# A change to a kernel

A Trainium2 kernel in raw Bass. Each change is traced through the code before it is run; then its result is given, and at the end why.

## The inputs

From the reference program:

~~~python
D_MODEL = 1024
BATCH = 1
SEQ = 256
DEPTH = 2
DEC_BATCH = 1
DEC_SEQ = 1024
PAST_LEN = 256
GRID_W = 64
N_HEADS = 16
HEAD_DIM = D_MODEL // N_HEADS
WIN_H = 8
WIN_W = 16
Q_BW = WIN_W
KEY_BW = 2 * WIN_W
CTX_QBLOCK = 128
D_FF = ((8 * D_MODEL // 3 + 255) // 256) * 256
N_BANDS = 16
PE_DIM = 1 + 2 * N_BANDS
FILT_W = 64
MOD_SHIFT = 0.05
DECAY_MIN = math.log(1e2) / 1.5
DECAY_MAX = math.log(1e2) / 0.3
N_HY = (DEPTH + 1) // 2
N_NA = DEPTH // 2
ALPHA = (2 * DEPTH) ** 0.25
BETA = (8 * DEPTH) ** -0.25
LN_EPS = 1e-5
kernel_name = "hyena_natten_deepnorm_dit_step"
_drawn_inputs = setup_inputs
def setup_inputs(seed: int = 0) -> dict:
    key = jax.random.key(seed)
    ks = iter(jax.random.split(key, 40))
    f32 = jnp.float32
    def nrm(shape, scale):
        return jax.random.normal(next(ks), shape, f32) * scale
    D = D_MODEL
    return {
        "x_prompt": nrm((BATCH, SEQ, D), 1.0),
        "x_sample": nrm((DEC_BATCH, DEC_SEQ, D), 1.0),
        "cache_k": nrm((DEC_BATCH, N_NA, N_HEADS, PAST_LEN, HEAD_DIM), 1.0),
        "cache_v": nrm((DEC_BATCH, N_NA, N_HEADS, PAST_LEN, HEAD_DIM), 1.0),
        "c": nrm((DEC_BATCH, D), 1.0),
        "c_ctx": nrm((D,), 1.0),
        "ada_w": nrm((DEPTH, D, 6 * D), 0.5 * D ** -0.5),
        "ada_b": nrm((DEPTH, 6 * D), 0.02),
        "ln1_g": 1.0 + nrm((DEPTH, D), 0.02),
        "ln1_b": nrm((DEPTH, D), 0.02),
        "ln2_g": 1.0 + nrm((DEPTH, D), 0.02),
        "ln2_b": nrm((DEPTH, D), 0.02),
        "ffn_w_in": nrm((DEPTH, D, 2 * D_FF), D ** -0.5),
        "ffn_w_out": nrm((DEPTH, D_FF, D), BETA * D_FF ** -0.5),
        "hy_w_in": nrm((N_HY, D, 3 * D), D ** -0.5),
        "hy_sconv_w": nrm((N_HY, 3, 3 * D), 3 ** -0.5),
        "hy_sconv_b": nrm((N_HY, 3 * D), 0.02),
        "hy_pe_w1": nrm((N_HY, PE_DIM, FILT_W), PE_DIM ** -0.5),
        "hy_pe_b1": nrm((N_HY, FILT_W), 0.02),
        "hy_pe_w2": nrm((N_HY, FILT_W, FILT_W), FILT_W ** -0.5),
        "hy_pe_b2": nrm((N_HY, FILT_W), 0.02),
        "hy_pe_w3": nrm((N_HY, FILT_W, 2 * D), FILT_W ** -0.5),
        "hy_sin_freq": 1.0 + nrm((N_HY, 2, FILT_W), 0.1),
        "hy_decay": jax.random.uniform(next(ks), (N_HY, 2 * D), f32, DECAY_MIN, DECAY_MAX),
        "hy_bias": nrm((N_HY, D), 1.0),
        "hy_w_out": nrm((N_HY, D, D), BETA * D ** -0.5),
        "na_w_qkv": nrm((N_NA, D, 3 * D), D ** -0.5),
        "na_rpb": nrm((N_NA, N_HEADS, 2 * WIN_H - 1, 2 * WIN_W - 1), 0.1),
        "na_w_out": nrm((N_NA, D, D), BETA * D ** -0.5),
    }
def setup_inputs(seed=0):
    import zlib
    import numpy as np
    out = dict(_drawn_inputs(seed))
    spreads = {}
    factors = {'cache_k': 8.0, 'cache_v': 7.547, 'na_rpb': 64.0}
    for name, (base, spread) in spreads.items():
        noise = np.random.default_rng([zlib.crc32(name.encode()), seed]).standard_normal(out[name].shape)
        drawn = base * np.exp(spread * noise) if base else spread * noise
        out[name] = __import__('jax').numpy.asarray(drawn.astype(out[name].dtype))
    for name, factor in factors.items():
        out[name] = (out[name] * factor).astype(out[name].dtype)
    return out
~~~

## The kernel

This version passes the check below. Parts that the changes do not touch are left out, as marked.

~~~python
import concourse.bass as bass
from concourse import mybir
from collections import namedtuple
from contextlib import ExitStack
import math
import numpy as np
F32 = mybir.dt.float32
F32R = mybir.dt.float32r
BF16 = mybir.dt.bfloat16
ALU = mybir.AluOpType
ACT = mybir.ActivationFunctionType
AX = mybir.AxisListType
D = 1024
KT = D // 128
LS, LP = 1024, 256
TOK = LS + LP
CHUNKS = ((0, 512), (512, 1024), (1024, TOK))
# ... lines 18 to 20 left out
NH, HD = 16, 64
# ... lines 22 to 24 left out
FILT, PE_DIM = 64, 33
TWO_PI_HI = 6.28125
TWO_PI_LO = 2 * math.pi - TWO_PI_HI
MAGIC = 12582912.0
MASKED = -1e30
RPB_H, RPB_W = 23, 63
BANDS = (0, 8, 24, 32)
# ... lines 32 to 37 stand in the diff
    with ctx:
        names = [0]
        def sb(name, shape, dt=F32, where=ctx):
            names[0] += 1
            return where.enter_context(nc.sbuf_tensor(f"{name}_{names[0]}", shape, dt))
        def sem(name, where=ctx):
            names[0] += 1
            if where is ctx:
                return ctx.enter_context(nc.semaphore(f"{name}_{names[0]}"))
            handle = nc.alloc_semaphore(f"{name}_{names[0]}")
            stage_sems.append(handle)
            return handle
# ... lines 50 to 58 left out
        ident = sb("ident", [128, 128])
        meanw = sb("meanw", [128, 128])
        par = sb("par", [128, 268])
# ... lines 62 to 64 left out
        adab = par[:, 168:268]
        mod = sb("mod", [128, 100, 2])
        silc = sb("silc", [128, 8, 2])
# ... lines 68 to 70 left out
        base_a = (nc.sbuf_base + 31) // 32 * 32
        a_h = sb("a_hi", [128, KT, TOK], F32R)
        a_l = sb("a_lo", [128, KT, TOK], F32R)
        base_w = (nc.sbuf_base + 31) // 32 * 32
        raw = sb("w_raw", [128, 2, 1024])
# ... lines 76 to 79 left out
        spec = dram("spec", (10, 128, 2, D))
# ... lines 81 to 89 left out
        w_hi, w_split, w_used = sem("w_hi"), sem("w_split"), sem("w_used")
# ... lines 91 to 93 left out
        def load_entry(sp, c, src, i=None, n=0, width=1024):
            if c >= 2:
                sp.wait_ge(w_split, at(c - 1, i, n))
            sp.dma_start(raw[:, c % 2, 0:width], src).then_inc(w_loaded[c % 2], 16)
# ... lines 98 to 105 left out
        def split_lo(pool, c, i=None, n=0, width=1024):
            s = c % 2
            pool.wait_ge(w_hi, at(c + 1, i, n))
            pool.tensor_tensor(wl[:, s, 0:width], raw[:, s, 0:width], wh[:, s, 0:width].bitcast(F32),
                               ALU.subtract).then_inc(w_split, 1)
# ... lines 111 to 118 left out
        def wsrc(w):
            return t["w_all"][w, :, :]
        def blocked(ap):
            return ap.rearrange("p (j r c) -> p r j c", j=4, c=16)
        def modulation(dve, done, layer, sc, sh, ln):
            m0 = layer * 48
            scale, shift = mod[:, m0 + sc * 8:m0 + sc * 8 + 8, :], mod[:, m0 + sh * 8:m0 + sh * 8 + 8, :]
            dve.tensor_scalar(aff[:, 0, :, :], scale, 1.0, None, ALU.add).then_inc(done, 1)
# ... lines 127 to 129 left out
            else:
                g = ln_p[:, ln, :].unsqueeze(2).to_broadcast([128, 8, 2])
                b = ln_p[:, ln + 1, :].unsqueeze(2).to_broadcast([128, 8, 2])
                dve.tensor_tensor(aff[:, 1, :, :], aff[:, 0, :, :], b, ALU.mult).then_inc(done, 1)
                dve.wait_ge(done, 2)
                dve.tensor_tensor(aff[:, 1, :, :], aff[:, 1, :, :], shift, ALU.add).then_inc(done, 1)
                dve.tensor_tensor(aff[:, 0, :, :], aff[:, 0, :, :], g, ALU.mult).then_inc(done, 1)
                dve.tensor_scalar(axs[:, :, :], ln_p[:, ln:ln + 2, :], ALPHA, None, ALU.mult).then_inc(done, 1)
# ... lines 138 to 140 left out
        with stage() as st:
# ... lines 142 to 144 left out
            def place(name, at_byte, shape, dt=F32):
                return nc.alloc_sbuf_tensor_at(f"{name}_f", shape, dt, offset=at_byte).ap()
            X0, X1, REST = base, base + 40960, base + 81920
            pq_h = [place(f"pq_hi{b}", (X0, base_a)[b], [128, 10, 2, 256], F32R) for b in range(2)]
            pq_l = [place(f"pq_lo{b}", (X0, base_a)[b] + 20480, [128, 10, 2, 256], F32R) for b in range(2)]
# ... lines 150 to 171 stand in the diff
            acc_a = place("ada_acc", REST + 18432, [128, 24, 2])
            tail = [place(f"t_tail{b}", base_a + 40960 * b, [128, 10, D]) for b in range(2)]
# ... lines 174 to 190 stand in the diff
                                 "a_in", "cb_in", "cb_ok", "ad_ok")]
# ... lines 192 to 198 stand in the diff
                return pg[1][:, g % 2 * 512:g % 2 * 512 + 512]
            def basis_part(j, hl):
                return bas[j // 5][:, j % 5, hl, :]
# ... lines 202 to 206 left out
            def basis_width(j):
                return 1024 if j < 8 else 256
            def xk(k, hl):
                return xs[k // 4][:, k % 4, hl, :]
            def x_done(eng, k):
                eng.wait_ge((xl_p, xl_v)[k % 2], k // 2 + 1)
# ... lines 213 to 240 stand in the diff
                    q, j = s // 10, s % 10
# ... lines 242 to 248 stand in the diff
                            load_x(k)
                    if 32 <= s <= 35:
                        sp.wait_ge(dft, s)
                        load_x(s - 28)
# ... lines 253 to 271 stand in the diff
                    for cc in range(2):
                        for role in range(3):
                            j = 3 * cc + role
                            load_entry(sp, ei + 2 + j, wsrc(i * 6 + (ei + 2 + j)), i, 6)
# ... lines 276 to 289 left out
            def _(pool):
                pool.memset(meanw[:, :], 1.0 / D)
                pool.memset(eps[:, :], EPS)
                def basis_lo(j):
                    w = basis_width(j)
                    pool.wait_ge(w_hi, j + 1)
                    pool.tensor_tensor(basis_part(j, 1)[:, 0:w], raw[:, j % 2, 0:w], basis_part(j, 0)[:, 0:w].bitcast(F32),
                                       ALU.subtract).then_inc(w_split, 1)
                def pq_low(g):
# ... lines 299 to 313 stand in the diff
                            pq_low(g)
                def x_low(k):
                    pool.wait_ge(xm_ok, k + 1)
                    pool.tensor_tensor(xk(k, 1), xr[k // 4][:, k % 4, 1, :], xk(k, 0).bitcast(F32),
                                       ALU.subtract).then_inc(xl_p, 1)
# ... lines 319 to 325 left out
            @block.scalar
            def _(act):
# ... lines 328 to 349 stand in the diff
                def odd_half(s):
# ... lines 351 to 357 stand in the diff
                    act.wait_ge(x_in[k], 16)
                    if k >= 4:
                        act.wait_ge(dft, 28 + k)
                    for p, (p0, p1) in enumerate(PARTS):
# ... lines 362 to 389 stand in the diff
                        window(g)
                        if g % 10:
# ... lines 392 to 400 left out
                def high(i, cc, r):
                    b0, b1, src = TR[r]
                    act.wait_ge(tr, 1 + i * 6 + (3 * cc + r + 1))
# ... lines 404 to 411 stand in the diff
                            j = 3 * cc + role
                            if role == 2:
# ... lines 414 to 417 left out
                            if role == 0:
                                act.wait_ge(tr, 1 + i * 6 + 3 * cc)
                                dst = za
                            elif role == 1:
                                act.wait_ge(x0_out, 1 + i * 32 + 16 * cc)
                                dst = zb
                            else:
                                act.wait_ge(s_out, i * 32 + (16 * cc + 16))
                                act.wait_ge(fold, i * 2 + (cc + 1))
                                dst = zb
                            tile = conv_p[:, i * 6 + j:i * 6 + j + 1, :]
                            act.activation(dst[:, :], pg[j % 2][:, 0:TOK], ACT.Identity,
                                           scale=tile[:, 0, 1:2], bias=tile[:, 0, 3:4]).then_inc(z_ok, 1)
                        high(i, cc, 2)
# ... lines 432 to 457 stand in the diff
                def generate(g):
# ... lines 459 to 482 stand in the diff
                    r = xr[k // 4][:, k % 4, 1, :]
                    for p, (p0, p1) in enumerate(PARTS):
                        ins = dve.tensor_scalar(r[:, p0:p1], r[:, p0:p1], aff[:, 0, k, p:p + 1], aff[:, 1, k, p:p + 1],
                                                ALU.mult, ALU.add)
                    ins.then_inc(xm_ok, 1)
                    if k % 2:
                        dve.wait_ge(xm_ok, k + 1)
                        dve.tensor_tensor(xk(k, 1), r, xk(k, 0).bitcast(F32), ALU.subtract).then_inc(xl_v, 1)
                for g in range(10):
                    generate(g)
                for s in range(40):
# ... lines 494 to 503 stand in the diff
                    if q == 3:
                        for k in X_AFTER.get(j, ()):
                            x_low(k)
                def low(i, cc, r):
                    b0, b1, src = TR[r]
                    dve.wait_ge(th_ok, i * 6 + (3 * cc + r + 1))
                    cs = slice(i * 256 + 128 * cc, i * 256 + 128 * cc + 128)
                    dve.tensor_tensor(t_l[:, b0:b1, cs], src[:, 0:128 * (b1 - b0)].rearrange("p (b c) -> p b c", c=128),
                                      t_h[:, b0:b1, cs].bitcast(F32), ALU.subtract).then_inc(tl_ok, 1)
                def ada_rows(tiles):
                    for n in tiles:
                        if n == 0:
                            dve.wait_ge(cb_ok, 1)
                        dve.wait_ge(a_in[n % 2], 16 * (n // 2) + 16)
                        for q in range(2):
                            if n or q:
                                dve.wait_ge(ad_ok, 2 * n + q)
                            dve.tensor_tensor_reduce(out=junk, in0=awr[n % 2], in1=cb[:, q, :].rearrange("p (a k) -> p a k", k=128),
                                                     scale=1.0, scalar=0.0, op0=ALU.mult, op1=ALU.add,
                                                     accum_out=acc_a[:, n, q:q + 1]).then_inc(ad_ok, 1)
                for i in range(4):
                    for cc in range(2):
                        for role in range(3):
# ... lines 527 to 536 left out
                            ins.then_inc(cst, 1)
                            dve.wait_ge(cst, i * 6 + (j + 1))
                            for n, (p0, p1) in enumerate(PARTS):
                                ins = dve.scalar_tensor_tensor(z[:, p0:p1 - 1], src[:, p0 + 1:p1], w[:, 0, 2:3],
                                                               z[:, p0:p1 - 1], ALU.mult, ALU.add)
                            ins.then_inc(conv, 1)
                            if role == 1:
                                dve.wait_ge(conv, 1 + i * 6 + (j + 1))
                                dve.tensor_tensor(zb[:, :], zb[:, :], za[:, :], ALU.mult).then_inc(s_ok, 1)
                                dve.wait_ge(s_ok, i * 2 + (cc + 1))
                                for p0, p1 in PARTS:
# ... lines 548 to 550 left out
                                    ins = dve.tensor_tensor(za[:, p0 + h:p1], zb[:, p0:p0 + h], back, ALU.subtract)
                                ins.then_inc(fold, 1)
# ... lines 553 to 557 left out
                        if i == 3 and cc == 0:
                            dve.wait_ge(ad_ok, 48)
                            dve.tensor_tensor(mod[:, 16:40, :], acc_a[:, :, :],
# ... lines 561 to 585 stand in the diff
                        pe.wait_ge(pl_ok, 10 * q + 10)
                    if s == 30:
                        pe.sem_inc(w_used, 10)
                    if q == 0:
                        pe.wait_ge(w_split, j + 1)
                    if s >= 3:
                        pe.wait_ge(spec_ev, 1 + s - 2)
# ... lines 593 to 595 left out
                    for side in range(2):
                        for k in range(ntaps):
                            blk = (side * ntaps + k) * 128
                            for term, (w, x) in enumerate(((wh_j, ph), (wh_j, pl), (wl_j, ph))):
                                last = pe.matmul(bank(s)[:, 256 * side:256 * side + 256], w[:, blk:blk + 128],
                                                 x[:, first[side] + k, j % 2, :], start=k == 0 and term == 0,
# ... lines 602 to 622 stand in the diff
                    transform(s)
                pe.sem_inc(tr, 1)
                pe.wait_ge(spec_ev, 41)
                pe.wait_ge(mod_ok, 1)
                def transposes(r):
                    b0, b1, dst = TR[r]
# ... lines 629 to 632 left out
                for i in range(4):
                    for cc in range(2):
                        for role in range(3):
                            j = 3 * cc + role
                            pe.wait_ge(w_split, i * 6 + (ei + j + 1))
# ... lines 638 to 660 left out
        with stage() as st:
            base = (nc.sbuf_base + 31) // 32 * 32
            sb("arena_c", [128, 25600], F32, st)
            def place(name, at_byte, shape, dt=F32):
                return nc.alloc_sbuf_tensor_at(f"{name}_c", shape, dt, offset=base + at_byte).ap()
# ... lines 666 to 678 left out
            pf = [st.enter_context(nc.psum_tensor(f"ps_fw{g}", [128, 2048], F32)) for g in range(2)]
# ... lines 680 to 976 left out
            c_in, z_out = [[sem(f"{n}{j}", st) for j in range(2)] for n in ("c_in", "z_out")]
# ... lines 978 to 1205 left out
                def place(name, at_byte, shape, dt=F32):
                    return nc.alloc_sbuf_tensor_at(f"{name}_l{layer}", shape, dt, offset=base + at_byte).ap()
# ... lines 1208 to 1236 left out
                    sem(n, st) for n in ("cb_in", "cb_ok", "aw_in", "ad_ok", "aw_in2", "ad_ok2", "md_ok", "md_r")]
# ... lines 1238 to 1256 left out
                def bank(n, w):
                    return pg[n % 4 // 3][:, n % 4 % 3 * 512:n % 4 % 3 * 512 + w]
# ... lines 1259 to 1293 left out
                    def load_row(n, r):
                        sp.wait_ge(ad_ok2, at(2 * n + 1, r, 20))
                        sp.dma_start(aw[:, :], t["ada_t"][at(32 + n, r, 10), :, :]).then_inc(aw_in2, 16)
# ... lines 1297 to 1849 left out
            def place(name, at_byte, shape, dt=F32):
                return nc.alloc_sbuf_tensor_at(names_of(name), shape, dt, offset=base + at_byte).ap()
# ... lines 1852 to 2169 left out
def host_layout(inputs):
# ... lines 2171 to 2183 left out
    out["cvec"] = np.stack([g["c"][0], g["c_ctx"]], -1).reshape(8, 128, 2).transpose(1, 0, 2)
    conv = np.concatenate([g["hy_sconv_w"][0], g["hy_sconv_b"]], 0).reshape(4, 3, 8, 128)[:, [1, 2, 0]]
    conv = conv.transpose(3, 2, 1, 0).reshape(128, 96)
    ln = np.stack([g[n][l] for l in range(2) for n in ("ln1_g", "ln1_b", "ln2_g", "ln2_b")]).reshape(8, 8, 128)
# ... lines 2188 to 2200 stand in the diff
        order = np.concatenate([np.arange(0, n, 2), np.arange(1, n, 2)])
        tt = np.linspace(0.0, 1.0, n, dtype=f)[:, None]
        w = (f(2.0 * math.pi / n) * np.arange(n, dtype=f))[:, None]
# ... lines 2204 to 2220 left out
    fwd = []
# ... lines 2222 to 2227 left out
        cas, cms, even = np.cos(x) + np.sin(x), np.cos(x) - np.sin(x), (m % 2 == 0)[None]
# ... lines 2229 to 2288 left out
~~~

## The check

Each version is built for the chip and then run in the instruction-level simulator with its race detector on. The run must end, and the outputs must be finite and agree with the reference within bounds. A version can fail by a data race, a semaphore race, a deadlock, NaN or inf, wrong values, a read of memory that it has not written, or a refusal by the build. The simulator fills memory that was never written with NaN and refuses most reads of bytes that still belong to an earlier tile.

## Change 1, to the kernel above

~~~diff
--- before.py
+++ after.py
@@ -32,6 +32,7 @@
 BIAS_X = (16, 8, 8, 0)
 BIAS_T = (0, 1, 1, 2)
 SH1, SC1, G1, SH2, SC2, G2 = range(6)
+E_PE = 7
 E_FILT, E_IN, E_FWD, E_INV, E_OUT, E_FFN, E_QKV = 10, 24, 9, 16, 8, 6 * FC, 24
 def hyena_natten_step(nc, t):
     ctx = ExitStack()
@@ -150,22 +151,26 @@
             bas = [place(f"basis{b}", (X1, base_a + 40960)[b], [128, 5, 2, 1024], F32R) for b in range(2)]
             xs = [place(f"x_split{b}", (X0, X1)[b], [128, 4, 2, TOK], F32R) for b in range(2)]
             xr = [place(f"x_raw{b}", (X0, X1)[b], [128, 4, 2, TOK]) for b in range(2)]
-            adw = [place("ada_early", base_a, [128, 8, 1024]), place("ada_early2", X1 + 8192, [128, 8, 1024])]
-            feats, arg, cyc, hd = [place(n, base_a + 61440 + 5120 * b, [p, TOK])
-                                   for b, (n, p) in enumerate((("feats", PE_DIM), ("arg", FILT), ("cyc", FILT), ("hd", FILT)))]
+            feats, arg, cyc, hd, hd2 = [place(n, base_a + 5120 * b, [p, TOK])
+                                        for b, (n, p) in enumerate((("feats", PE_DIM), ("arg", 128), ("cyc", 128),
+                                                                    ("hd", FILT), ("hd2", 128)))]
+            w1 = place("pe_w1", base_a + 25600, [PE_DIM, FILT])
+            w2 = place("pe_w2", base_a + 26112, [FILT, 128])
+            adw = place("ada_early", base_a + 26624, [128, E_PE, 1024])
+            gaps = [base_a + 66560 + 4096 * n for n in range(4)]
+            w3h, w3l = [[place(f"{n}{b}", gaps[2 * v + b], [128, 2, 256], F32R) for b in range(2)]
+                        for v, n in enumerate(("w3_hi", "w3_lo"))]
+            odd = [place(f"odd{b}", gaps[b] + 2048, [128, 256]) for b in range(2)]
             win = place("win", base_w + 8192, [128, 2, 2, 256])
             pq = place("pq", base_w + 12288, [128, 2, 2, 256])
-            w3 = place("pe_w3", base_w + 16384, [FILT, 2, 2, 256])
+            w3 = place("pe_w3", base_w + 16384, [128, 2, 2, 256])
             dec = place("dec", base_w + 20480, [128, 2, 2, 256])
-            hd2 = place("hd2", REST, [FILT, TOK])
-            gout = place("gout", REST + 5120, [128, 4, 2, 256])
-            odd = place("odd", REST + 13312, [128, 2, 256])
-            hdb = place("hdb", REST + 15360, [FILT, 2, 128])
-            negt = place("negt", REST + 16384, [128, 10])
-            cvec = place("cvec", REST + 16448, [128, 8, 2])
-            w1 = place("pe_w1", REST + 16512, [PE_DIM, FILT])
-            w2 = place("pe_w2", REST + 16768, [FILT, FILT])
-            fcol = place("fcol", REST + 17024, [FILT, 4])
+            hs = place("hd_split", REST, [128, TOK], F32R)
+            gout = place("gout", REST + 5120, [128, 2, 2, 256])
+            negt = place("negt", REST + 9216, [128, 10])
+            cvec = place("cvec", REST + 9280, [128, 8, 2])
+            fcol = place("fcol", REST + 9344, [128, 4])
+            acc_e = place("ada_acc_e", REST + 9376, [128, 16 - E_PE, 2])
             za = place("za", REST, [128, TOK])
             zb = place("zb", REST + 5120, [128, TOK])
             cb = place("silu_c", REST + 10240, [128, 2, 1024])
@@ -174,17 +179,21 @@
             awr = [tail[b][:, 0:8, 896:1024] for b in range(2)]
             junk = tail[0][:, 0:8, 768:896]
             pg = [st.enter_context(nc.psum_tensor(f"ps_in{g}", [128, 1536], F32)) for g in range(2)]
-            pt = st.enter_context(nc.psum_tensor("ps_tr", [128, 512], F32))
-            pa = st.enter_context(nc.psum_tensor("ps_ad", [128, 512], F32))
-            m_in, c_in, hdb_ok, mlp_mm, arg_ok, dve_s, hd_ok = [
-                sem(n, st) for n in ("m_in", "c_in", "hdb_ok", "mlp_mm", "arg_ok", "dve_s", "hd_ok")]
+            pta = st.enter_context(nc.psum_tensor("ps_tr", [128, 1024], F32))
+            pt, pa = pta[:, 0:512], pta[:, 512:1024]
+            pe_ad = pg[1][:, 1024:1024 + 2 * E_PE]
+            m_in, c_in, cv_in, ng_in, mlp_mm, arg_ok, dve_s, silc_ok, sin_ok, hs_hi, hs_ok, w3_hi, w3_ok, zero = [
+                sem(n, st) for n in ("m_in", "c_in", "cv_in", "ng_in", "mlp_mm", "arg_ok", "dve_s", "silc_ok", "sin_ok", "hs_hi", "hs_ok",
+                                     "w3_hi", "w3_ok", "zero")]
+            er_in = [sem(f"er_in{b}", st) for b in range(2)]
+            er_ok = sem("er_ok", st)
             f_w = [sem(f"f_w{b}", st) for b in range(2)]
-            g_out = [sem(f"g_out{b}", st) for b in range(4)]
-            ag_in = [sem(f"ag_in{b}", st) for b in range(8)]
+            g_out = [sem(f"g_out{b}", st) for b in range(2)]
+            ag_in = [sem(f"ag_in{b}", st) for b in range(E_PE)]
             x_in = [sem(f"x_in{k}", st) for k in range(KT)]
-            dec_ok, pe_k, win_ok, ker_ok, pq_ok, ph_ok, pl_ok, dft, odd_ok, spec_ev, pe_c, mod_ok = [
-                sem(n, st) for n in ("dec_ok", "pe_k", "win_ok", "ker_ok", "pq_ok", "ph_ok", "pl_ok", "dft", "odd_ok", "spec_ev",
-                                 "pe_c", "mod_ok")]
+            dec_ok, pe_k, win_ok, ker_ok, pq_v, pq_p, ph_ok, pl_ok, dft, odd_ok, spec_ev, pe_c, mod_ok = [
+                sem(n, st) for n in ("dec_ok", "pe_k", "win_ok", "ker_ok", "pq_v", "pq_p", "ph_ok", "pl_ok", "dft", "odd_ok",
+                                 "spec_ev", "pe_c", "mod_ok")]
             coef, xh_ok, xm_ok, xl_p, xl_v = [sem(n, st) for n in ("coef", "xh_ok", "xm_ok", "xl_p", "xl_v")]
             z_ok, conv, cst, s_ok, fold, tr, th_ok, tl_ok, s_out, x0_out, a_in, cb_in, cb_ok, ad_ok = [
                 sem(n, st) for n in ("z_ok", "conv", "cst", "s_ok", "fold", "tr", "th_ok", "tl_ok", "s_out", "x0_out",
@@ -192,7 +201,14 @@
             a_in = [a_in, sem("a_in1", st)]
             block = st.enter_context(nc.Block())
             TR = ((0, 4, pt), (4, 8, pa), (8, 10, pt))
-            ps_mlp = pg[1]
+            HALVES = ((0, 640), (640, TOK))
+            ps_mlp = (pg[0], pta)
+            ROWS_AT = range(9, 9 + 2 * (16 - E_PE))
+            def made_pq(eng, g):
+                if g < 20:
+                    eng.wait_ge(pq_v, g + 1)
+                else:
+                    eng.wait_ge(pq_p, g - 19)
             def bank(s):
                 return pg[0][:, s % 3 * 512:s % 3 * 512 + 512]
             def gbank(g):
@@ -213,28 +229,33 @@
             X_AFTER = {1: (0,), 2: (1,), 4: (2,), 5: (3,), 7: (4,), 9: (5, 6, 7)}
             @block.sync
             def _(sp):
-                for dst, src in ((feats[:, :], t["feats"]), (w1[:, :], t["pe_w1"]), (w2[:, :], t["pe_w2"]),
-                                 (fcol[:, :], t["fcol"])):
+                for dst, src in ((feats[:, :], t["feats"]), (w1[:, :], t["pe_w1"]), (fcol[:, :], t["fcol"]),
+                                 (w2[:, :], t["pe_w2"])):
                     sp.dma_start(dst, src).then_inc(m_in, 16)
-                for dst, src in ((cvec[:, :, :], t["cvec"]), (negt[:, :], t["negt"]), (par[:, :], t["par"]),
-                                 (ident[:, :], t["ident"])):
-                    sp.dma_start(dst, src).then_inc(c_in, 16)
                 def load_gen(q):
                     sp.dma_start(w3[:, q % 2, :, :], t["pe_w3"][q, :, :, :]).then_inc(f_w[q % 2], 16)
                     sp.dma_start(dec[:, q % 2, :, :], t["dec"][q, :, :, :]).then_inc(f_w[q % 2], 16)
-                def load_early(b):
-                    sp.dma_start(adw[b // 4][:, 2 * (b % 4):2 * (b % 4) + 2, :],
-                                 t["ada"][2 * b:2 * b + 2, :, :].rearrange("a p k -> p a k")).then_inc(ag_in[b], 16)
+                def load_early(m):
+                    sp.dma_start(adw[:, m, :], t["ada"][m, :, :]).then_inc(ag_in[m], 16)
+                def load_row(n):
+                    sp.dma_start(raw[:, n % 2, :], t["ada_e"][n, :, :]).then_inc(er_in[n % 2], 16)
                 def load_x(k):
                     sp.dma_start(xr[k // 4][:, k % 4, 1, :], t["x"][k, :, :]).then_inc(x_in[k], 16)
+                sp.dma_start(cvec[:, :, :], t["cvec"]).then_inc(cv_in, 16)
+                load_early(0)
                 load_gen(0)
-                for b in range(4):
-                    load_early(b)
+                load_early(1)
+                sp.dma_start(cb[:, :, :], t["crow"]).then_inc(cb_in, 16)
+                sp.dma_start(negt[:, :], t["negt"]).then_inc(ng_in, 16)
+                load_early(2)
+                load_early(3)
                 load_entry(sp, 0, wsrc(0))
+                for m in range(4, E_PE):
+                    load_early(m)
                 load_entry(sp, 1, wsrc(1))
-                for b in range(4, 8):
-                    load_early(b)
                 load_gen(1)
+                for dst, src in ((par[:, :], t["par"]), (ident[:, :], t["ident"])):
+                    sp.dma_start(dst, src).then_inc(c_in, 16)
                 for j in range(2, 10):
                     load_entry(sp, j, wsrc(j)[:, 0:basis_width(j)], width=basis_width(j))
                 for s in range(40):
@@ -242,7 +263,15 @@
                     if s in (2, 12):
                         sp.wait_ge(pe_k, 10 * q + 10)
                         sp.wait_ge(win_ok, 10 * q + 10)
+                        sp.wait_ge(w3_ok, q + 1)
                         load_gen(q + 2)
+                    if s == 8:
+                        sp.wait_ge(w_split, 10)
+                        load_row(0)
+                        load_row(1)
+                    if s > 9 and s in ROWS_AT and s % 2 == 0 and s // 2 - 3 < 16 - E_PE:
+                        sp.wait_ge(er_ok, s - 8)
+                        load_row(s // 2 - 3)
                     if s == 30:
                         sp.wait_ge(dft, 30)
                         for k in range(4):
@@ -253,19 +282,19 @@
                     sp.wait_ge(spec_ev, 1 + s + 1)
                     a = j // 2
                     for side, tile in enumerate((a, 4 + (a ^ 1)) if j < 8 else (8, 9)):
-                        sp.dma_start(spec[tile, :, j % 2, 256 * q:256 * q + 256], gout[:, s % 4, side, :]).then_inc(g_out[s % 4], 16)
-                    if s == 20:
+                        sp.dma_start(spec[tile, :, j % 2, 256 * q:256 * q + 256], gout[:, s % 2, side, :]).then_inc(g_out[s % 2], 16)
+                    if s == 28:
+                        sp.wait_ge(er_ok, 2 * (16 - E_PE))
                         load_entry(sp, ei, wsrc(ei))
                         load_entry(sp, ei + 1, wsrc(ei + 1))
-                for b in range(4):
-                    sp.wait_ge(g_out[b], 320)
+                for b in range(2):
+                    sp.wait_ge(g_out[b], 640)
                 sp.sem_inc(x0_out, 1)
                 def load_ada(n):
                     if n >= 2:
                         sp.wait_ge(ad_ok, 2 * n - 2)
                     sp.dma_start(awr[n % 2], t["ada_t"][n, :, :].rearrange("p (a k) -> p a k", k=128)).then_inc(a_in[n % 2], 16)
                 sp.wait_ge(dft, 40)
-                sp.dma_start(cb[:, :, :], t["crow"]).then_inc(cb_in, 16)
                 load_ada(0)
                 load_ada(1)
                 for i in range(4):
@@ -299,15 +328,40 @@
                     pool.wait_ge(ph_ok, g + 1)
                     pool.tensor_tensor(pq_l[g // 10 % 2][:, g % 10, :, :], pq[:, g % 2, :, :],
                                        pq_h[g // 10 % 2][:, g % 10, :, :].bitcast(F32), ALU.subtract).then_inc(pl_ok, 1)
-                basis_lo(0)
+                def pq_make(g):
+                    if g < 20:
+                        return
+                    pool.wait_ge(ker_ok, g + 1)
+                    pool.wait_ge(pl_ok, g - 1)
+                    pool.tensor_tensor(pq[:, g % 2, 0, :], win[:, g % 2, 0, :], win[:, g % 2, 1, :], ALU.add)
+                    pool.tensor_tensor(pq[:, g % 2, 1, :], win[:, g % 2, 0, :], win[:, g % 2, 1, :],
+                                       ALU.subtract).then_inc(pq_p, 1)
+                def w3_low(q):
+                    pool.wait_ge(w3_hi, q + 1)
+                    pool.tensor_tensor(w3l[q % 2], w3[:, q % 2, :, :], w3h[q % 2].bitcast(F32), ALU.subtract).then_inc(w3_ok, 1)
+                def hidden_low(h):
+                    c0, c1 = HALVES[h]
+                    pool.wait_ge(hs_hi, h + 1)
+                    pool.tensor_tensor(hs[64:128, c0:c1], hd2[64:128, c0:c1], hs[64:128, c0:c1].bitcast(F32),
+                                       ALU.subtract).then_inc(hs_ok, 1)
+                w3_low(0)
+                pool.wait_ge(w3_ok, 1)
+                hidden_low(0)
+                hidden_low(1)
+                pool.wait_ge(hs_ok, 2)
                 for g in range(10):
                     pq_low(g)
-                    if g == 7:
-                        basis_lo(1)
+                    if g in (1, 7):
+                        basis_lo(g // 7)
+                    if g == 4:
+                        w3_low(1)
                 for s in range(30):
                     if s < 8:
                         basis_lo(s + 2)
+                    if s in (8, 18):
+                        w3_low(s // 10 + 2)
                     for g in made_in(s):
+                        pq_make(g)
                         if g % 10:
                             pq_low(g - 1)
                         if g % 10 == 9:
@@ -328,22 +382,27 @@
                 def basis_hi(j):
                     w = basis_width(j)
                     act.wait_ge(w_loaded[j % 2], 16 * (j // 2) + 16)
-                    if j == 1:
-                        act.wait_ge(pe_c, 16)
+                    if j == 5:
+                        act.wait_ge(pe_c, E_PE)
                     act.activation(basis_part(j, 0)[:, 0:w], raw[:, j % 2, 0:w], ACT.Copy).then_inc(w_hi, 1)
                 def decay(q):
                     act.wait_ge(f_w[q % 2], 32 * (q // 2) + 32)
                     act.activation(dec[:, q % 2, :, :], dec[:, q % 2, :, :], ACT.Abs).then_inc(dec_ok, 1)
                     act.wait_ge(dec_ok, q + 1)
+                def w3_high(q):
+                    act.wait_ge(f_w[q % 2], 32 * (q // 2) + 32)
+                    if q >= 2:
+                        act.wait_ge(pe_k, 10 * q - 10)
+                    act.activation(w3h[q % 2], w3[:, q % 2, :, :], ACT.Copy).then_inc(w3_hi, 1)
                 def window(g):
                     if g >= 2:
-                        act.wait_ge(pq_ok, g - 1)
+                        made_pq(act, g - 2)
                     act.activation(win[:, g % 2, :, :], dec[:, g // 10 % 2, :, :], ACT.Exp,
                                    scale=negt[:, g % 10:g % 10 + 1]).then_inc(win_ok, 1)
                 def pq_high(g):
-                    act.wait_ge(pq_ok, g + 1)
+                    made_pq(act, g)
                     if g == 10:
-                        act.wait_ge(pe_c, 16)
+                        act.wait_ge(pe_c, E_PE)
                     if g >= 20 and g % 10 == 0:
                         act.wait_ge(dft, g - 10)
                     act.activation(pq_h[g // 10 % 2][:, g % 10, :, :], pq[:, g % 2, :, :], ACT.Copy).then_inc(ph_ok, 1)
@@ -351,7 +410,7 @@
                     act.wait_ge(dft, s + 1)
                     if s >= 2:
                         act.wait_ge(spec_ev, 1 + s - 1)
-                    act.activation(odd[:, s % 2, :], bank(s)[:, 256:512], ACT.Copy).then_inc(odd_ok, 1)
+                    act.activation(odd[s % 2], bank(s)[:, 256:512], ACT.Copy).then_inc(odd_ok, 1)
                 def x_high(k):
                     if k == 0:
                         act.wait_ge(coef, 5)
@@ -362,28 +421,41 @@
                         ins = act.activation(xk(k, 0)[:, p0:p1], xr[k // 4][:, k % 4, 1, p0:p1], ACT.Identity,
                                              scale=aff[:, 0, k, p:p + 1], bias=aff[:, 1, k, p:p + 1])
                     ins.then_inc(xh_ok, 1)
-                act.wait_ge(c_in, 64)
-                act.activation(silc[:, :, :], cvec[:, :, :], ACT.Silu).then_inc(hd_ok, 1)
-                act.wait_ge(arg_ok, 1)
-                act.activation(hd[:, :], arg[:, :], ACT.Sin).then_inc(hd_ok, 1)
-                basis_hi(0)
-                act.wait_ge(arg_ok, 2)
-                act.activation(hd2[:, :], arg[:, :], ACT.Sin).then_inc(hd_ok, 1)
-                act.wait_ge(hd_ok, 3)
-                act.activation(hdb[:, 0, :], hd2[:, 0:128], ACT.Copy).then_inc(hd_ok, 1)
-                act.activation(hdb[:, 1, :], hd2[:, LS:LS + 128], ACT.Copy).then_inc(hd_ok, 1)
+                def sine(layer, h):
+                    c0, c1 = HALVES[h]
+                    act.wait_ge(arg_ok, 2 * layer + h + 1)
+                    if layer == 0:
+                        act.activation(hd[:, c0:c1], arg[0:FILT, c0:c1], ACT.Sin).then_inc(sin_ok, 1)
+                    else:
+                        act.activation(hd2[:, c0:c1], arg[:, c0:c1], ACT.Sin).then_inc(sin_ok, 1)
+                        act.wait_ge(sin_ok, 2 * layer + h + 1)
+                        act.activation(hs[:, c0:c1], hd2[:, c0:c1], ACT.Copy).then_inc(hs_hi, 1)
+                act.wait_ge(cv_in, 16)
+                act.activation(silc[:, :, :], cvec[:, :, :], ACT.Silu).then_inc(silc_ok, 1)
+                sine(0, 0)
+                sine(0, 1)
+                w3_high(0)
+                sine(1, 0)
+                act.wait_ge(cb_in, 16)
+                act.activation(cb[:, :, :], cb[:, :, :], ACT.Silu).then_inc(cb_ok, 1)
+                sine(1, 1)
+                act.wait_ge(ng_in, 16)
                 decay(0)
                 for g in range(10):
                     window(g)
                     if g:
                         pq_high(g - 1)
-                    if g == 8:
-                        basis_hi(1)
+                    if g in (2, 8):
+                        basis_hi(g // 8)
+                    if g == 5:
+                        w3_high(1)
                 pq_high(9)
                 for s in range(40):
                     q, j = s // 10, s % 10
                     if s < 8:
                         basis_hi(s + 2)
+                    if s in (8, 18):
+                        w3_high(q + 2)
                     if q < 3 and j == 0:
                         decay(q + 1)
                     for g in made_in(s):
@@ -404,8 +476,6 @@
                     act.activation(t_h[:, b0:b1, slice(i * 256 + 128 * cc, i * 256 + 128 * cc + 128)],
                                    src[:, 0:128 * (b1 - b0)].rearrange("p (b c) -> p b c", c=128),
                                    ACT.Copy).then_inc(th_ok, 1)
-                act.wait_ge(cb_in, 16)
-                act.activation(cb[:, :, :], cb[:, :, :], ACT.Silu).then_inc(cb_ok, 1)
                 for i in range(4):
                     for cc in range(2):
                         for role in range(3):
@@ -432,26 +502,28 @@
             @block.vector
             def _(dve):
                 dve.wait_ge(m_in, 64)
-                for layer, (b, q) in enumerate(((0, 2), (1, 3))):
-                    dve.wait_ge(mlp_mm, layer + 1)
-                    dve.tensor_scalar(arg[:, :], ps_mlp[0:FILT, 0:TOK], fcol[:, b:b + 1],
-                                      fcol[:, q:q + 1], ALU.add, ALU.mult).then_inc(dve_s, 1)
-                    dve.wait_ge(dve_s, 5 * layer + 1)
-                    dve.tensor_scalar(cyc[:, :], arg[:, :], 1.0 / (2 * math.pi), MAGIC, ALU.mult,
-                                      ALU.add).then_inc(dve_s, 1)
-                    dve.wait_ge(dve_s, 5 * layer + 2)
-                    dve.tensor_scalar(cyc[:, :], cyc[:, :], MAGIC, None, ALU.subtract).then_inc(dve_s, 1)
-                    dve.wait_ge(dve_s, 5 * layer + 3)
-                    dve.scalar_tensor_tensor(arg[:, :], cyc[:, :], -TWO_PI_HI, arg[:, :], ALU.mult,
-                                             ALU.add).then_inc(dve_s, 1)
-                    dve.wait_ge(dve_s, 5 * layer + 4)
-                    dve.scalar_tensor_tensor(arg[:, :], cyc[:, :], -TWO_PI_LO, arg[:, :], ALU.mult,
-                                             ALU.add).then_inc(dve_s, 1)
-                    dve.wait_ge(dve_s, 5 * layer + 5)
-                    dve.tensor_scalar(arg[:, :], arg[:, :], 3.1415925, -3.1415925, ALU.min,
-                                      ALU.max).then_inc(arg_ok, 1)
-                dve.wait_ge(hd_ok, 5)
-                dve.memset(hdb[:, :, 0:1], 0.0).then_inc(hdb_ok, 1)
+                def phase(layer, h):
+                    n, p = 2 * layer + h, (FILT, 128)[layer]
+                    c0, c1 = HALVES[h]
+                    a, c = arg[0:p, c0:c1], cyc[0:p, c0:c1]
+                    if layer:
+                        dve.wait_ge(sin_ok, h + 1)
+                    dve.wait_ge(mlp_mm, n + 1)
+                    dve.tensor_scalar(a, ps_mlp[h][0:p, 0:640], fcol[0:p, layer:layer + 1],
+                                      fcol[0:p, layer + 2:layer + 3], ALU.add, ALU.mult).then_inc(dve_s, 1)
+                    dve.wait_ge(dve_s, 5 * n + 1)
+                    dve.tensor_scalar(c, a, 1.0 / (2 * math.pi), MAGIC, ALU.mult, ALU.add).then_inc(dve_s, 1)
+                    dve.wait_ge(dve_s, 5 * n + 2)
+                    dve.tensor_scalar(c, c, MAGIC, None, ALU.subtract).then_inc(dve_s, 1)
+                    dve.wait_ge(dve_s, 5 * n + 3)
+                    dve.scalar_tensor_tensor(a, c, -TWO_PI_HI, a, ALU.mult, ALU.add).then_inc(dve_s, 1)
+                    dve.wait_ge(dve_s, 5 * n + 4)
+                    dve.scalar_tensor_tensor(a, c, -TWO_PI_LO, a, ALU.mult, ALU.add).then_inc(dve_s, 1)
+                    dve.wait_ge(dve_s, 5 * n + 5)
+                    dve.tensor_scalar(a, a, 3.1415925, -3.1415925, ALU.min, ALU.max).then_inc(arg_ok, 1)
+                for layer in range(2):
+                    for h in range(2):
+                        phase(layer, h)
                 dve.sem_inc(spec_ev, 1)
                 dve.sem_inc(conv, 1)
                 dve.sem_inc(tl_ok, 1)
@@ -459,24 +531,41 @@
                     dve.wait_ge(win_ok, g + 1)
                     dve.wait_ge(pe_k, g + 1)
                     ker = win[:, g % 2, :, :].rearrange("p a b -> p (a b)")
-                    dve.scalar_tensor_tensor(ker, ker, 0.05, gbank(g), ALU.add, ALU.mult).then_inc(ker_ok, 1)
+                    if g % 10 in (0, 8):
+                        dve.scalar_tensor_tensor(ker, ker, 0.05, gbank(g), ALU.add, ALU.mult).then_inc(zero, 1)
+                        dve.wait_ge(zero, g // 10 * 2 + g % 10 // 8 + 1)
+                        dve.memset(win[0:1, g % 2, 1, :], 0.0).then_inc(ker_ok, 1)
+                    else:
+                        dve.scalar_tensor_tensor(ker, ker, 0.05, gbank(g), ALU.add, ALU.mult).then_inc(ker_ok, 1)
+                    if g >= 20:
+                        return
                     dve.wait_ge(ker_ok, g + 1)
                     if g >= 2:
                         dve.wait_ge(pl_ok, g - 1)
                     dve.tensor_tensor(pq[:, g % 2, 0, :], win[:, g % 2, 0, :], win[:, g % 2, 1, :], ALU.add)
                     dve.tensor_tensor(pq[:, g % 2, 1, :], win[:, g % 2, 0, :], win[:, g % 2, 1, :],
-                                      ALU.subtract).then_inc(pq_ok, 1)
+                                      ALU.subtract).then_inc(pq_v, 1)
+                def early_row(n):
+                    r, q = n // 2, n % 2
+                    if n == 0:
+                        dve.wait_ge(cb_ok, 1)
+                    else:
+                        dve.wait_ge(er_ok, n)
+                    if q == 0:
+                        dve.wait_ge(er_in[r % 2], 16 * (r // 2) + 16)
+                    dve.tensor_tensor_reduce(out=pta[:, :], in0=raw[:, r % 2, :], in1=cb[:, q, :], scale=1.0, scalar=0.0,
+                                             op0=ALU.mult, op1=ALU.add, accum_out=acc_e[:, r, q:q + 1]).then_inc(er_ok, 1)
                 def combine(s):
                     j = s % 10
-                    if s >= 4:
-                        dve.wait_ge(g_out[s % 4], 32 * (s // 4))
+                    if s >= 2:
+                        dve.wait_ge(g_out[s % 2], 32 * (s // 2))
                     dve.wait_ge(odd_ok, s + 1)
                     even = bank(s)[:, 0:256]
-                    dve.tensor_tensor(gout[:, s % 4, 0, :], even, odd[:, s % 2, :], ALU.add)
+                    dve.tensor_tensor(gout[:, s % 2, 0, :], even, odd[s % 2], ALU.add)
                     if j % 2 == 0:
-                        ins = dve.tensor_tensor(gout[:, s % 4, 1, :], even, odd[:, s % 2, :], ALU.subtract)
+                        ins = dve.tensor_tensor(gout[:, s % 2, 1, :], even, odd[s % 2], ALU.subtract)
                     else:
-                        ins = dve.scalar_tensor_tensor(gout[:, s % 4, 1, :], even, -1.0, odd[:, s % 2, :], ALU.mult, ALU.add)
+                        ins = dve.scalar_tensor_tensor(gout[:, s % 2, 1, :], even, -1.0, odd[s % 2], ALU.mult, ALU.add)
                     ins.then_inc(spec_ev, 1)
                 def x_low(k):
                     dve.wait_ge(xh_ok, k + 1)
@@ -494,10 +583,17 @@
                     q, j = s // 10, s % 10
                     for g in made_in(s):
                         generate(g)
-                    if s == 20:
-                        dve.wait_ge(pe_c, 16)
-                        dve.tensor_tensor(mod[:, 0:16, :], pa[:, 0:32].rearrange("p (a b) -> p a b", b=2),
-                                          adab[:, 0:16].unsqueeze(2).to_broadcast([128, 16, 2]), ALU.add).then_inc(mod_ok, 1)
+                    if s in ROWS_AT:
+                        early_row(s - ROWS_AT[0])
+                    if s == ROWS_AT[-1] + 1:
+                        dve.wait_ge(pe_c, E_PE)
+                        dve.wait_ge(c_in, 32)
+                        dve.wait_ge(er_ok, len(ROWS_AT))
+                        dve.tensor_tensor(mod[:, 0:E_PE, :], pe_ad.rearrange("p (a b) -> p a b", b=2),
+                                          adab[:, 0:E_PE].unsqueeze(2).to_broadcast([128, E_PE, 2]), ALU.add)
+                        dve.tensor_tensor(mod[:, E_PE:16, :], acc_e[:, :, :],
+                                          adab[:, E_PE:16].unsqueeze(2).to_broadcast([128, 16 - E_PE, 2]),
+                                          ALU.add).then_inc(mod_ok, 1)
                         dve.wait_ge(mod_ok, 1)
                         modulation(dve, coef, 0, SC1, SH1, None)
                     combine(s)
@@ -561,25 +657,39 @@
                                               adab[:, 16:40].unsqueeze(2).to_broadcast([128, 24, 2]), ALU.add)
             @block.tensor
             def _(pe):
-                def early_tile(m):
-                    if m == 0:
-                        pe.wait_ge(hd_ok, 1)
-                    w = adw[m // 8][:, m % 8, :]
-                    pe.wait_ge(ag_in[m // 2], 16)
-                    for k in range(8):
-                        last = pe.matmul(pa[:, 2 * m:2 * m + 2], w[:, k * 128:k * 128 + 128], silc[:, k, :],
+                def early_part(m, h):
+                    if m == 0 and h == 0:
+                        pe.wait_ge(silc_ok, 1)
+                    if h == 0:
+                        pe.wait_ge(ag_in[m], 16)
+                    for k in range(4 * h, 4 * h + 4):
+                        last = pe.matmul(pe_ad[:, 2 * m:2 * m + 2], adw[:, m, k * 128:k * 128 + 128], silc[:, k, :],
                                          start=k == 0, stop=k == 7)
-                    last.then_inc(pe_c, 1)
+                    if h:
+                        last.then_inc(pe_c, 1)
+                def hidden(layer, h):
+                    if layer:
+                        pe.wait_ge(sin_ok, h + 1)
+                    t0 = HALVES[h][0]
+                    for c0, c1 in ((0, 512), (512, 640)):
+                        if layer == 0:
+                            last = pe.matmul(ps_mlp[h][0:FILT, c0:c1], w1[:, :], feats[:, t0 + c0:t0 + c1], start=True, stop=True)
+                        else:
+                            last = pe.matmul(ps_mlp[h][:, c0:c1], w2[:, :], hd[:, t0 + c0:t0 + c1], start=True, stop=True)
+                    last.then_inc(mlp_mm, 1)
                 def taps(g):
                     q, n = g // 10, g % 10
                     if n == 0:
-                        pe.wait_ge(f_w[q % 2], 32 * (q // 2) + 32)
+                        pe.wait_ge(w3_ok, q + 1)
+                    if g in (0, 4):
+                        pe.wait_ge(hs_ok, g // 4 + 1)
                     if g >= 2:
                         pe.wait_ge(ker_ok, g - 1)
-                    fwd = hd2[:, n * 128:n * 128 + 128]
-                    bwd = hdb[:, n // 8, :] if n in (0, 8) else fwd
-                    pe.matmul(gbank(g)[:, 0:256], fwd, w3[:, q % 2, 0, :], start=True, stop=True)
-                    pe.matmul(gbank(g)[:, 256:512], bwd, w3[:, q % 2, 1, :], start=True, stop=True).then_inc(pe_k, 1)
+                    for way in range(2):
+                        for term, w in enumerate((w3h, w3l)):
+                            last = pe.matmul(gbank(g)[:, 256 * way:256 * way + 256], hs[:, n * 128:n * 128 + 128],
+                                             w[q % 2][:, way, :], start=term == 0, stop=term == 1)
+                    last.then_inc(pe_k, 1)
                 def transform(s):
                     q, j = s // 10, s % 10
                     if j == 0:
@@ -602,21 +712,17 @@
                                                  stop=k == ntaps - 1 and term == 2)
                     last.then_inc(dft, 1)
                 pe.wait_ge(m_in, 64)
-                for c0, c1 in CHUNKS:
-                    last = pe.matmul(ps_mlp[0:FILT, c0:c1], w1[:, :], feats[:, c0:c1], start=True, stop=True)
-                last.then_inc(mlp_mm, 1)
-                for m in range(4):
-                    early_tile(m)
-                pe.wait_ge(hd_ok, 2)
-                for c0, c1 in CHUNKS:
-                    last = pe.matmul(ps_mlp[0:FILT, c0:c1], w2[:, :], hd[:, c0:c1], start=True, stop=True)
-                last.then_inc(mlp_mm, 1)
-                pe.wait_ge(hdb_ok, 1)
+                hidden(0, 0)
+                hidden(0, 1)
+                early_part(0, 0)
+                hidden(1, 0)
+                early_part(0, 1)
+                early_part(1, 0)
+                hidden(1, 1)
+                early_part(1, 1)
                 for g in range(10):
                     taps(g)
-                    if 1 <= g <= 6:
-                        early_tile(2 * g + 2)
-                        early_tile(2 * g + 3)
+                    early_part(2 + g // 2, g % 2)
                 for s in range(40):
                     for g in made_in(s):
                         taps(g)
@@ -2188,13 +2294,17 @@
     out["par"] = np.concatenate([conv, ln.transpose(2, 0, 1).reshape(128, 64), cols(g["hy_bias"][0]),
                                  cols(g["ada_b"].reshape(-1)), np.zeros((128, 4), f)], 1)
     out["ident"] = np.eye(128, dtype=f)
-    out["ada"] = g["ada_w"][0][:, :2048].reshape(8, 128, 16, 128).transpose(2, 1, 0, 3).reshape(16, 128, 1024)
+    early = g["ada_w"][0][:, :2048]
+    out["ada"] = early.reshape(8, 128, 16, 128).transpose(2, 1, 0, 3).reshape(16, 128, 1024)[:E_PE]
+    out["ada_e"] = early.T.reshape(16, 128, 1024)[E_PE:]
     rows = np.concatenate([g["ada_w"][0][:, 2048:], g["ada_w"][1]], 1).T.reshape(80, 128, 1024)
     out["ada_t"] = np.concatenate([rows, np.zeros((3, 128, 1024), f)])
     out["crow"] = np.broadcast_to(np.stack([g["c"][0], g["c_ctx"]]), (128, 2, 1024))
-    out["pe_w1"], out["pe_w2"] = g["hy_pe_w1"][0], g["hy_pe_w2"][0]
-    out["fcol"] = np.stack([g["hy_pe_b1"][0], g["hy_pe_b2"][0], g["hy_sin_freq"][0, 0], g["hy_sin_freq"][0, 1]], 1)
-    out["pe_w3"] = g["hy_pe_w3"][0].reshape(FILT, 2, 4, 256).transpose(2, 0, 1, 3)
+    out["pe_w1"], out["pe_w2"] = g["hy_pe_w1"][0], np.concatenate([g["hy_pe_w2"][0]] * 2, 1)
+    fcol = np.stack([g["hy_pe_b1"][0], g["hy_pe_b2"][0], g["hy_sin_freq"][0, 0], g["hy_sin_freq"][0, 1]], 1)
+    out["fcol"] = np.concatenate([fcol] * 2, 0)
+    w3 = g["hy_pe_w3"][0].reshape(FILT, 2, 4, 256).transpose(2, 0, 1, 3)
+    out["pe_w3"] = np.concatenate([w3] * 2, 1)
     out["dec"] = np.broadcast_to(g["hy_decay"][0].reshape(2, 4, 256).transpose(1, 0, 2)[:, None], (4, 128, 2, 256))
     feats, negt = [], []
     for n in (LS, LP):
~~~

### Trace

1. The diff in order.
- `E_PE = 7` is added.
- Places: `feats, arg, cyc, hd, hd2` go to base_a + 0..25600; `w1`, `w2`, `adw` (7 tiles) follow from base_a+25600; `w3_hi/lo` and `odd` go into `gaps` from base_a+66560; `hs`, `gout` (2 slots), `negt`, `cvec`, `fcol`, `acc_e` go into REST.
- PSUM: `pta` of 1024 columns is split into `pt` and `pa`; `pe_ad` is pg[1] columns 1024..1038.
- Semaphores: `pq_ok` becomes `pq_v`/`pq_p`; `er_in`, `er_ok`, `hs_*`, `w3_*`, `zero` and others are new.
- SP: new load order, `load_row`, earlier `cb`. Pool: `pq_make`, `w3_low`, `hidden_low`. ACT: `sine`, `w3_high`. DVE: `phase`, `early_row`. PE: `hidden`, `early_part`, split `taps`. Host: `ada_e`, doubled `pe_w2`, `fcol`, `pe_w3`.

2. Places at base_a. The five tiles end at 25600. `w1` takes [PE_DIM, 64], 256 bytes, to 25856. `w2` at 26112 takes 512 bytes, to 26624. `adw` takes 7*4096 = 28672, to 55296. `bas[1]` starts at 40960 and has five j slots of 8192 (2*1024*4), to 81920, so `adw` m=4..6 (43008..55296), and the end of m=3 from 40960, lie under j=5 (40960..49152) and j=6 (49152..57344). `basis_hi(5)` waits `pe_c` 7, which is all early tiles. That covers ACT; Pool's low part follows through `w_hi`. `pq_h[1]` at base_a..20480 and `pq_l[1]` 20480..40960 cover feats, arg, cyc, hd, hd2, w1, w2 and adw 0..3 up to 40960.

3. Does anything still read these when `pq_high(10)` writes? It waits `made_pq(10)` and `pe_c` 7. The bytes of g=10..19 are [0..20480): feats, arg, cyc, hd. PE's `hidden` reads precede `early_part(1, 1)` in PE order and `pe_c` 7 is after them. `hd2` at 20480 is read by ACT's copy and Pool's `hidden_low`; `pq_l[1]` is written by Pool behind `pool.wait_ge(hs_ok, 2)`. DVE's arg/cyc accesses precede arg_ok. These close.

4. Gaps. `bas[1]` slots have 2 halves of 1024; j=8 and j=9 use width 256. j=8 sits at 40960+3*8192 = 65536: hi 65536..66560 used, free 66560..69632; lo 69632..70656, free 70656..73728. j=9: hi 73728..74752, free 74752..77824, lo 77824..78848, free to 81920. `gaps` = 66560, 70656, 74752, 78848, each 3072 free. w3 tiles are 2048 bytes, `odd` 1024 at gap+2048. `odd` uses gaps[0] and gaps[1]: 68608..69632 and 72704..73728. All fit. The basis write for j≥8 is limited by `w`, and the matmul for j≥8 presumably reads `ntaps` blocks; two taps times two sides is 512, but basis width is 256, so ntaps is 1 there; that line is left out, and the loads already use 256.

5. Does a later user of that region collide? `tail` at base_a is loaded after `dft` 40: `awr` takes columns 896..1024 of blocks 0..7, `junk` in tail[0] columns 768..896. tail[1] is base_a+40960..81920; awr[1] block b occupies 40960+4096b+3584..4096b+45056. With gaps at 66560 = 40960+25600, block 6 (65536..69632) covers awr at 69120..69632, which overlaps `odd[0]` 68608..69632. `odd[0]` is read by DVE `combine(38)`, and SP's load waits `dft` 40 but, before that, `g_out[b]` 640 for both slots. The last stores follow spec_ev 41, so combine(39) is done. That closes it: 20 stores by slot times two tiles times 16 = 640.

6. REST: `hs` is TOK*4 = 5120. `gout` 2*2*256*4 = 4096, 5120..9216. negt 40 bytes, cvec 64, fcol 16 to 9360, `acc_e` at 9376 is 9*2*4 = 72, to 9448. `cb` starts 10240, 8192 bytes, to 18432, then acc_a. Disjoint. `zb` at 5120 overlaps gout and acc_e, written after the transforms.

7. base_w: raw is [128,2,1024] = 8192; win, pq, w3, dec follow at 4096 each, to 24576, as before. `wl`/`wh` at left-out lines are aliased as they already were.

8. PSUM. pg is 2*3 banks, pta 2 banks: total 8. `ps_mlp` = (pg[0], pta), columns 0..640. `gbank` uses pg[1] columns 0..1024; `pe_ad` uses bank 2 of pg[1]. `early_part(m)` interleaves with `hidden` on other banks. Halves h=0 and h=1 of one m share one accumulation group. The first matmul of m+1 clears bits of the bank, but m's group has finished, since parts go (0,0),(0,1),(1,0),(1,1) and then 2..6 in order. `early_part(2 + g // 2, g % 2)` for g=0..9 gives m=2..6. Data remain.

9. Bank conflicts: DVE `phase(0,0)` reads pg[0] while PE writes pta. `hidden(1,0)` waits sin_ok 1, which follows arg_ok, after the DVE read of ps_mlp[0]. `transform(0)` writes pg[0], after `ker_ok` progress. `early_row` writes `pta` fully as [128,1024]: a discarded output across two banks, at s=9..26, after phase reads. pa is otherwise used by transposes, after `spec_ev` 41 and mod_ok. Does a VectorE output spanning two banks break a rule? The skill's PSUM page limits a matmul output, not VectorE; its dtype is fp32, which is legal. Successive rows wait er_ok n. The reading of `raw` and `cb` is two SBUF inputs, one quadrant.

10. `cb` in the DVE ada path: ACT's Silu at `cb_in` 16; crow load comes early and is on its own semaphore. `early_row(0)` waits cb_ok 1. Later `ada_rows` waits cb_ok 1, still met.

11. raw slots: entries 0..9 load with `w_split`; last basis j=9 gives w_split 10, then rows 0 and 1 at SP s=8. ACT reads raw j=9 through `w_hi`, before w_split. Rows: `ROWS_AT = range(9, 27)`, n=0..17, r=0..8. `load_row(s//2-3)` at s=10: row 2, waits er_ok 2, which is both q of row 0. s=20: row 7, er_ok 12 is rows 0..5, right. s=22: row 8, er_ok 14, r=6 finished, slot 0. s=24: 9 < 9 false. Counts of er_in: row 8 needs 16*4+16 = 80; slot 0 loads 0,2,4,6,8 = 5. Good.

12. Deadlock test: SP at s=10 waits er_ok 2, made by DVE at s=9 and s=10 before combine(10). DVE s=10 row 0 q=1 runs ahead of `combine(10)`, needing g_out for s=8, stored by SP at s=8. SP at s=8 waits w_split 10: Pool's `basis_lo(9)` at s=7. SP at s=9 waits spec_ev 11 for combine(9), which follows early_row(0) needing row 0, loaded at s=8. No cycle. Entry loads at s=28 wait er_ok 18; transform 30 does `pe.sem_inc(w_used, 10)`. `load_entry(ei)`, with ei presumably 10, waits w_split 9 or 10, met. er_ok 18 comes at s=26.

13. load_gen(2) at SP s=2 waits pe_k 10, win_ok 10, `w3_ok` 1. load_gen(3) at s=12 waits pe_k 20, win_ok 20 and w3_ok 2. `w3_high(2)` at ACT s=8 waits f_w and pe_k 10. `w3_low(2)` Pool s=8. w3h[0] written while taps(0..9) used: pe_k 10 done. `w3_high(3)` at s=18, pe_k 20. When does taps(20) run? `made_in` is left out; g=20 falls within s 10..19. Pool's w3_low(2) at s=8 precedes. Pool's w3_low(1) at g=4 waits ACT's w3_high(1) at g=5: ACT's g=5 needs made_pq(3), and pq_high(4), from DVE pq_v 5, which needs pl_ok 3 (Pool g=2). Pool at g=4 first did pq_low(4), needing pq_high(4) at ACT g=5, just before w3_high. No cycle. w3_low(1) needs load_gen(1), issued after load_entry(1), with no wait.

14. Does load_gen(1)'s `dec` race? Decay(1) waits f_w. `dec` slot 0 reload waits win_ok 10. Good.

15. Startup: ACT sine(0,0) waits arg_ok 1 from phase(0,0), PE hidden(0,0). `phase(1,0)` waits sin_ok 1, mlp_mm 3. mlp_mm order: hidden(0,0)=1, (0,1)=2, (1,0)=3, (1,1)=4, matching n+1. sin_ok for layer 1: waits 3 and 4. PE `early_part(0,0)` waits silc_ok. ACT w3_high(0) before sine(1,0) needs f_w only. Pool w3_low(0), then hidden_low. hs_hi 1 after sine(1,0).

16. hs: ACT copies all 128 partitions as hi, then Pool overwrites partitions 64..127 with hd2 minus hi; its f32r output is read back in place through `bitcast`. w2 doubled gives identical halves. taps: sum over K=128 of hs·w3h, with w3 doubled, gives (hi+lo)·w3h and, with w3l, the rest. `hs` in REST is 128 partitions. taps(0) waits hs_ok 1 (columns 0..640, n=0..4); n=4 is columns 512..640, within the first half; g=4 waits 2, early, harmless. For g in 4.., n=5 begins column 640. Right.

17. Zeroing: old hdb set the first column's tap of bwd to zero for n=0 and 8. Now `memset(win[0:1, g%2, 1, :])` after the product: tap index 0 is partition 0, way 1. (1+0.05)*0 formerly gave zero too. The count `g//10*2 + g%10//8 + 1` gives 1,2,3,4... matching.

18. pq: g≥20 on Pool waits ker_ok g+1 and `pl_ok` g-1. The subtraction pl_ok order: Pool's own pq_low(g-2) precedes. Window(g) for g≥22 waits pq_p g-21: made_pq(g-2) gives pq_p ≥ g-2-19. Right. The first Pool write to pq at g=20 waits pl_ok 19, so pq_low(18) is done, and pq_high(18) before it. DVE's pq writes of g=18 preceded pq_v 19, which ACT saw. In pq_make, does the ADD without its own increment escape? Pool is a FIFO by the Trainium skill, but cores of consecutive instructions are not ordered across partitions; here each core reads its own 16 partitions, and pq_p fires from the second instruction.

19. DVE `pq_v` for g=20 window slot: window(20) waits pq_v 19, window(21) pq_v 20. Pool `pq_low(19)` runs in the loop at g=20: `pq_make(20)` then `pq_low(19)`. pq_make(20) writes slot 0, pq_low(19) reads slot 1. At g=21 pq_make waits pl_ok 20, issued in g=20's branch. At g%10==9 (g=29) the tail is pq_low(29). ACT's pq_high(g-1) mirrors. No cycle: ACT window(21) needs pq_v 20, and pq_high(20) needs pq_p 1.

20. c_in now has par and ident only, 32; DVE waits 32 at s=27 before using adab, and `modulation(dve, coef, ...)`. Does an earlier reader of par exist without waiting? Conv uses come later, via z_ok behind ACT, whose `conv_p` scale follows x_high's coef wait. PE's ident use follows mod_ok. Closed. m_in 64 covers feats, w1, fcol, w2, on PE and DVE.

21. `modulation` reads `mod[:, 0:16]`, both writers on DVE, wait mod_ok 1 only from the second. Could the first tensor_tensor's write be unseen? SH1 = columns 0..8 and SC1 = 8..16; the first write covers 0..7. The skill says a DVE read after write without a semaphore is unsafe directly behind the writer; here the second's completion increment is waited on, and in-order completion on VectorE's FIFO covers the earlier. The same form is in combine, whose first write also carries no increment.

22. x placement: `xr[0]` at X0 and xs[1]/xr[1] at X1 are not under base_a; `adw` second half at X1 is gone. x loads wait dft 30. `coef` now arrives at s=27, before x_high at k=0. `x_low` on DVE at q=3. Fine.

23. The host: `ada_e` is early.T reshaped (16,128,1024)[7:], row tile r giving partition = output column, dot with crow silu: acc_e matches mod 7..15. `ada` sliced to 7. Shapes of DRAM tensors presumably follow host arrays.

24. Forecast. No fault stands after these steps. The riskiest access is the reuse of `raw` for rows between basis and weights, closed by `sp.wait_ge(er_ok, 2 * (16 - E_PE))` and `w_split` 10; next is `early_row`'s scratch output over two PSUM banks. A pass is expected.

Verdict before the run: it passes the check (chance of passing: 77 in 100).

### Result

The version deadlocked.

~~~text
DeadlockException: Deadlock detected!
simulate(): machine quiescent with 23 timeline(s) still parked — deadlock:
  core 0 I-129: parked on SemWait { wait: SyncWait { sync_type: semaphore, id: 103, ant_name: Some("w_split_17"), wait_mode: sem_ge_imm, wait_value: Some(8), wait_reg: None }, receive_overhead_ns: 0 }
  core 0 I-1433: parked on SemWait { wait: SyncWait { sync_type: semaphore, id: 126, ant_name: Some("g_out0_41"), wait_mode: sem_ge_imm, wait_value: Some(32), wait_reg: None }, receive_overhead_ns: 11 }
  core 0 I-2439: parked on SemWait { wait: SyncWait { sync_type: semaphore, id: 146, ant_name: Some("ker_ok_61"), wait_mode: sem_ge_imm, wait_value: Some(16), wait_reg: None }, receive_overhead_ns: 29 }
  core 0 I-486: parked on SemWait { wait: SyncWait { sync_type: semaphore, id: 149, ant_name: Some("ph_ok_64"), wait_mode: sem_ge_imm, wait_value: Some(16), wait_reg: None }, receive_overhead_ns: 35 }
[cut]
~~~

## Trying a fix

The message, cut after four waits, shows a cycle. SP's `w_split` 8 is likely `load_entry` for j=9, issued before SP's store loop. The eighth `w_split` is Pool's `basis_lo(7)` at s=5, behind `pq_low(15)`, parked on `ph_ok` 16. ACT's `pq_high(15)` needs `pq_v` 16 from DVE's `generate(15)`. DVE is parked in `combine(2)` on `g_out0` 32, the store of s=0, which SP has not reached. PE's `ker_ok` 16 is `taps(17)`, also behind `generate(15)`. Cutting `gout` to two slots moved the first store wait from `combine(4)` to `combine(2)`. A repair must issue early stores before that load. The smaller `gout` makes room in REST, so SP's order is mended; `load_entry` 8 stays, since its wait passed.

~~~diff
--- before.py
+++ after.py
@@ -257,5 +257,5 @@
                 for dst, src in ((par[:, :], t["par"]), (ident[:, :], t["ident"])):
                     sp.dma_start(dst, src).then_inc(c_in, 16)
-                for j in range(2, 10):
+                for j in range(2, 9):
                     load_entry(sp, j, wsrc(j)[:, 0:basis_width(j)], width=basis_width(j))
                 for s in range(40):
@@ -266,4 +266,6 @@
                         sp.wait_ge(w3_ok, q + 1)
                         load_gen(q + 2)
+                    if s == 2:
+                        load_entry(sp, 9, wsrc(9)[:, 0:basis_width(9)], width=basis_width(9))
                     if s == 8:
                         sp.wait_ge(w_split, 10)
~~~

At s=2 SP has issued stores 0 and 1, so `combine(2)` and `combine(3)` can pass and `generate(15)` follows. Pool then reaches `basis_lo(7)`. ACT wants entry 9 only at s=7, and SP's `w_split` 10 wait at s=8 comes later, so no new cycle is seen. Load counts and slots stay the same. The left-out `made_in` and a fault hidden behind the deadlock, a race or a numerical one, are the remaining risks. Chance of passing: 80 in 100.

The patched version passed the check.

The run confirms that entry 9, issued at s=2, lets the stores of s=0 and s=1 go first, and the check met no second fault behind the deadlock; the patched version was not run on a chip. The patch cures the fault and keeps the two-slot `gout`. It gives up issuing entry 9 ahead of the store loop: that load now also follows the waits before `load_gen(2)`. ACT's own wait is not among the four printed, so that ACT stood at `pq_high(15)` is inferred. The try's "must" was too strong: four slots, given room, would put the first store wait back at `combine(4)`, as in the earlier version.

## Why change 1 failed

The deciding rule lies in the code's own waits: each queue stops at an unmet one, so nothing that SP issues later can free a wait that SP itself is standing at. The earlier version had the same load loop. Four slots protected it, because its first store wait fell two iterations later, after `generate` had run for those iterations. A chip should hang as well (not run).

The trace in hindsight. Step 12 went wrong. It started its deadlock test at "SP at s=10" and s=8, taking it that SP had already entered the store loop, and closed with "No cycle". Step 1 had noted `gout` with two slots, but step 6 only summed its bytes; step 11 accepted "entries 0..9 load with `w_split`" without asking what SP holds back meanwhile. Step 19 also misplaced `pq_low(19)`, without harm here: `if g % 10:` skips it at g=20, and the `if g % 10 == 9:` branch has already run it at g=19, so `pl_ok` 20 comes from there.

Running the first trips would have raised it. The printed `combine` changes from `s >= 4` to `s >= 2`, and Pool's `basis_lo(s + 2)` sets how far Pool must get before SP's last basis load can go. Between s=2 and s=5, Pool and ACT take more `generate` results; also `odd_half(4)` waits `spec_ev` 4, which is `combine(2)`. The bodies of `made_in` and the `odd_half` call are left out, so the exact g is known only from the message.

To carry over. When a change cuts the slots of a buffer that one queue drains, find the first producer trip that now waits and check that every wait ahead of the matching drain on that queue can be met without anything that comes behind that trip's wait, prologue loads included.
